# A change to a kernel

A Trainium2 kernel in raw Bass. Each change is traced through the code before it is run; then its result is given, and at the end why.

## The inputs

From the reference program:

~~~python
D_MODEL = 1024
BATCH = 1
SEQ = 1024
DEPTH = 1
CHUNK = 64
POOL_WIDTH = D_MODEL // 2
POOL_WINDOWS = (2, 4, 8, 16)
N_POOL_GROUPS = len(POOL_WINDOWS)
POOL_GROUP = POOL_WIDTH // N_POOL_GROUPS
ATTN_WIDTH = D_MODEL - POOL_WIDTH
HEAD_DIM = 64
N_HEADS = ATTN_WIDTH // HEAD_DIM
Q_BLOCK = 128
IN_WIDTH = POOL_WIDTH + 3 * ATTN_WIDTH + N_HEADS
N_EXPERTS = 32
TOP_K = 4
D_EXPERT = D_MODEL
SWIGLU_LIMIT = 7.0
SWIGLU_ALPHA = 1.702
EXPERT_BLOCK = 128
RMS_EPS = 1e-5
kernel_name = 'hybrid_pool_fox_moe_block'
_drawn_inputs = setup_inputs
def setup_inputs(seed: int = 0) -> dict:
    key = jax.random.key(seed)
    ks = jax.random.split(key, 16)
    f32 = jnp.float32
    L = DEPTH
    def nrm(k, shape, scale):
        return jax.random.normal(k, shape, f32) * scale
    return {
        'x': nrm(ks[0], (BATCH, SEQ, D_MODEL), 1.0),
        'g_mix': 1.0 + nrm(ks[1], (L, D_MODEL), 0.05),
        'w_in': nrm(ks[2], (L, D_MODEL, IN_WIDTH), D_MODEL ** -0.5),
        'b_forget': 2.0 + nrm(ks[3], (L, N_HEADS), 0.5),
        'w_pool': nrm(ks[4], (L, N_POOL_GROUPS, POOL_GROUP, POOL_GROUP), POOL_GROUP ** -0.5),
        'pool_scale': 1.0 + nrm(ks[5], (L, POOL_WIDTH), 0.1),
        'w_out': nrm(ks[6], (L, D_MODEL, D_MODEL), D_MODEL ** -0.5),
        'g_ffn': 1.0 + nrm(ks[7], (L, D_MODEL), 0.05),
        'w_router': nrm(ks[8], (L, D_MODEL, N_EXPERTS), D_MODEL ** -0.5),
        'b_router': nrm(ks[9], (L, N_EXPERTS), 0.01),
        'w_up': nrm(ks[10], (L, N_EXPERTS, D_MODEL, 2 * D_EXPERT), D_MODEL ** -0.5),
        'b_up': nrm(ks[11], (L, N_EXPERTS, 2 * D_EXPERT), 0.01),
        'w_down': nrm(ks[12], (L, N_EXPERTS, D_EXPERT, D_MODEL), D_EXPERT ** -0.5),
        'b_down': nrm(ks[13], (L, N_EXPERTS, D_MODEL), 0.01),
        'g_final': 1.0 + nrm(ks[14], (D_MODEL,), 0.05),
    }
def setup_inputs(seed=0):
    import zlib
    import numpy as np
    out = dict(_drawn_inputs(seed))
    spreads = {}
    factors = {'b_up': 8.0, 'b_down': 8.0}
    for name, (base, spread) in spreads.items():
        noise = np.random.default_rng([zlib.crc32(name.encode()), seed]).standard_normal(out[name].shape)
        drawn = base * np.exp(spread * noise) if base else spread * noise
        out[name] = __import__('jax').numpy.asarray(drawn.astype(out[name].dtype))
    for name, factor in factors.items():
        out[name] = (out[name] * factor).astype(out[name].dtype)
    return out
~~~

## The kernel

This version passes the check below. Parts that the changes do not touch are left out, as marked.

~~~python
from contextlib import ExitStack, nullcontext
import numpy as np
import concourse.bass as bass
from concourse import mybir
F32 = mybir.dt.float32
F32R = mybir.dt.float32r
BF16 = mybir.dt.bfloat16
I32 = mybir.dt.int32
U32 = mybir.dt.uint32
ALU = mybir.AluOpType
ACT = mybir.ActivationFunctionType
AX = mybir.AxisListType
P = 128
D = 1024
S = 1024
KT = D // P
NT = S // P
PW = 512
NG = 4
PAD = 16
AW = 512
HD = 64
NH = AW // HD
# ... lines 24 to 29 left out
CW = 512
NCH = 6
# ... lines 32 to 40 left out
U_PIECES = KT - NATIVE
AHEAD = 2
PIECES = U_PIECES + 4
SLOT = (0, 2, 1, 3, 0, 4, 1, 2, 0, 3, 1, 4)
class Map:
    def __init__(self, nc, at, end):
        self.nc, self.at, self.end = nc, at, end
    def take(self, name, shape, dt, at=None):
        size = 1
        for n in shape[1:]:
            size *= n
        size *= 2 if dt == BF16 else 4
        off = self.at if at is None else at
        if at is None:
            self.at += (size + 31) // 32 * 32
            assert self.at <= self.end, (name, self.at, self.end)
        return self.nc.alloc_sbuf_tensor_at(name, shape, dt, offset=off)
def build(nc, x, g_mix, w_in, b_forget, w_pool, pool_scale, w_out, g_ffn, w_router, b_router,
          w_up, b_up, w_down, b_down, g_final, ident_in, out):
    ctx = ExitStack()
    with ctx:
        def sem(name):
            return ctx.enter_context(nc.semaphore(name))
# ... lines 64 to 72 left out
        raw_at = keep.at
        raw = [keep.take(f"weights{i}", [P, KT, CW], F32) for i in range(NCH)]
        raw_r = [keep.take(f"weights{i}_r", [P, KT, CW], F32R, at=raw_at + 4 * KT * CW * i) for i in range(NCH)]
        yp_hi = keep.take("y_pool_hi", [P, 4, S], F32R, at=raw_at + 4 * KT * CW * 2)
        ya_hi = keep.take("y_attn_hi", [P, 4, S], F32R, at=raw_at + 4 * KT * CW * 3)
        h_rest = keep.take("h_t_rest", [P, KT, S], F32R, at=raw_at + 4 * KT * CW * 4)
        ident = keep.take("ident", [P, P], F32)
# ... lines 80 to 86 left out
        ps = ctx.enter_context(nc.psum_tensor("ps", [P, 8 * 512], F32))
        psum = [ps[:, i * 512:(i + 1) * 512] for i in range(8)]
# ... lines 89 to 115 left out
        QS = [m.take(f"q_stack{i}", [P, S], F32R) for i in range(2)]
        KS = [m.take(f"k_stack{i}", [P, S], F32R) for i in range(2)]
        maskb = m.take("mask", [P, P], BF16)
        s_on = sem("attn_consts")
# ... lines 120 to 133 left out
        u_at = m.at
# ... lines 135 to 137 left out
        pout = [m.take(f"pool_out{i}", [P, S], F32) for i in range(2)]
# ... lines 139 to 142 left out
        QK_ROWS = HD + 2
        QA = [m.take(f"q_and_ones{i}", [P, S], F32R, at=u_at + 4 * S * i) for i in range(2)]
        KA = [m.take(f"k_rest_and_neg_c{i}", [P, S], F32R, at=u_at + 4 * S * (2 + i)) for i in range(2)]
        VH = [m.take(f"v_head{i}", [P, NT, HD], F32, at=pout_at + 4 * NT * HD * i) for i in range(2)]
        wp = m.take("w_pool_sb", [P, NG, P], F32)
        wf = m.take("w_f", [P, KT, NH], F32)
        wf_r = m.take("w_f_rounded_and_rest", [P, KT, 32 + NH], F32R)
        psc = m.take("pool_scale_col", [P, NG], F32)
        bfc = m.take("b_forget_col", [NH, 1], F32)
# ... lines 152 to 157 left out
        N_V, N_U, N_Q, GRP = 0, NT, NT + 8, NT + 24
# ... lines 159 to 171 left out
        s_wf = sem("w_f_split")
        s_wi = [sem(f"w_in_landed{i}") for i in range(4)]
        s_wo = [sem(f"w_out_landed{i}") for i in range(2)]
        W_SLOT, HI_SLOT = (0, 2, 0, 2), (1, 3, 1, 3)
        s_g = sem("proj_group")
        s_ge = [sem("proj_even_evacuated"), sem("proj_odd_evacuated")]
        s_st = [sem(f"proj_stored{i}") for i in range(4)]
        s_qh = sem("qk_rounded")
# ... lines 180 to 186 stand in the diff
        s_fa = sem("forget_act")
        s_fx = sem("neg_log_f_done")
        s_nc = sem("neg_c_stored")
        s_rc = sem("rcount_set")
        s_uv = sem("pool_dve")
        s_pm = sem("pool_product")
        s_pe = sem("pool_evacuated")
        s_ps = [sem(f"pool_stored{i}") for i in range(2)]
# ... lines 195 to 197 left out
        count = 4
        for g in range(NG):
            count += (g + 1) + 3
            POOL_DONE.append(count)
        def quarter(t, q):
            return t[:, 2 * q:2 * q + 2, :]
        def load_qk(sp, h, s):
            q = bass.ds(h * HD, HD)
            for part in range(2):
                sp.dma_start(QS[s][part * HD:(part + 1) * HD].bitcast(F32), qk_d[0, part, q]).then_inc(s_ld[s], 16)
            for part in range(2):
                sp.dma_start(KS[s][part * HD:(part + 1) * HD].bitcast(F32), qk_d[1, 0, q]).then_inc(s_ld[s], 16)
            sp.dma_start(QA[s][0:HD].bitcast(F32), qk_d[0, 0, q]).then_inc(s_ld[s], 16)
            sp.dma_start(KA[s][0:HD].bitcast(F32), qk_d[1, 1, q]).then_inc(s_ld[s], 16)
            sp.dma_start(KA[s][HD:QK_ROWS].bitcast(F32), negc_d[bass.ds(h, 1)].rearrange("h a s -> (h a) s")).then_inc(s_ld[s], 16)
        def load_v(eng, h, s):
            q = bass.ds(h * HD, HD)
            eng.dma_start(VH[s][:], v_d[:, q].rearrange("(k p) d -> p k d", p=P)).then_inc(s_lv[s], 16)
        with nc.Block() as block:
            def w_round(act, c, q):
# ... lines 218 to 221 left out
                act.activation(quarter(raw_r[HI_SLOT[c]], q), quarter(raw[W_SLOT[c]], q), ACT.Copy).then_inc(s_va, 1)
            def w_rest(dve, c, q):
                dve.wait_ge(s_va, 4 * c + q + 1)
                dve.tensor_tensor(quarter(raw_r[W_SLOT[c]], q), quarter(raw[W_SLOT[c]], q),
                                  quarter(raw_r[HI_SLOT[c]], q).bitcast(F32), ALU.subtract).then_inc(s_vb, 1)
            def h_round(act, i):
                for b in range(2):
                    act.wait_ge(s_tr, 2 * i + b + 1)
                    act.activation(hT_r[:, 4 * b:4 * b + 4, i * P:(i + 1) * P],
                                   psum[4 + b][:].rearrange("p (k t) -> p k t", k=4), ACT.Copy).then_inc(s_hh, 1)
            def h_take_rest(dve, i):
                for b in range(2):
                    dve.wait_ge(s_hh, 2 * i + b + 1)
                    k, tok = slice(4 * b, 4 * b + 4), slice(i * P, (i + 1) * P)
                    dve.tensor_tensor(h_rest[:, k, tok], psum[4 + b][:].rearrange("p (k t) -> p k t", k=4),
                                      hT_r[:, k, tok].bitcast(F32), ALU.subtract).then_inc(s_hl, 1)
            def stored_before(slot):
                k = slot // 4
                return 16 * min(k, 2) + 32 * max(k - 2, 0)
            def store(sp, n):
                if n < N_U:
                    sp.wait_ge(s_ge[n % 2], n // 2 + 1)
                    sp.dma_start(v_d[n * P:(n + 1) * P, :], stage[n % 4][:]).then_inc(s_st[n % 4], 16)
# ... lines 245 to 248 left out
                sp.dma_start(qk_d[ft // 4, 0, rows, cols], stage_hi[n % 4][:].bitcast(F32)).then_inc(s_st[n % 4], 16)
                sp.wait_ge(s_ql, n - N_Q + 1)
                sp.dma_start(qk_d[ft // 4, 1, rows, cols], stage_lo[n % 4][:].bitcast(F32)).then_inc(s_st[n % 4], 16)
            @block.sync
            def _(sp):
                sp.dma_start(grow[0:1, :], g_mix).then_inc(s_c, 16)
                sp.dma_start(xt[0][:], x_rows[0:P, :]).then_inc(s_x[0], 16)
                sp.dma_start(ident[:], ident_in).then_inc(s_id, 16)
                sp.dma_start(xt[1][:], x_rows[P:2 * P, :]).then_inc(s_x[1], 16)
                for i in range(2, NT):
# ... lines 259 to 262 left out
                    if i == 3:
                        sp.dma_start(raw[W_SLOT[1]][:], pro_chunks[1]).then_inc(s_wi[1], 16)
                sp.dma_start(wf[:], cols(w_in0, PW + 3 * AW, NH)).then_inc(s_c2, 16)
# ... lines 266 to 272 left out
                sp.dma_start(raw[W_SLOT[2]][:], pro_chunks[2]).then_inc(s_wi[2], 16)
                sp.wait_ge(s_g, N_Q)
                sp.dma_start(raw[W_SLOT[3]][:], pro_chunks[3]).then_inc(s_wi[3], 16)
                for n in range(N_Q, GRP):
                    store(sp, n)
                    if n == N_Q + 12:
                        for slot in range(2):
                            sp.wait_ge(s_st[slot], stored_before(N_Q + slot + 4))
                        sp.wait_ge(s_on, 4)
# ... lines 282 to 286 left out
            def _(pool):
# ... lines 288 to 294 left out
                pool.memset(maskb[:], 0.0).then_inc(s_on, 1)
                pool.wait_ge(s_on, 1)
                pool.affine_select(out=maskb[:], in_=maskb[:], pattern=[[-1, P]], compare_op=ALU.is_ge,
                                   fill=NEG, base=0, channel_multiplier=1).then_inc(s_on, 1)
# ... lines 299 to 301 left out
                for s in range(2):
                    pool.wait_ge(s_on, 2 + s)
                    pool.memset(QA[s][HD:QK_ROWS].bitcast(F32), 1.0).then_inc(s_on, 1)
                pool.wait_ge(s_ps[0], 16 * NG // 2)
                pool.wait_ge(s_ps[1], 16 * NG // 2)
                for slot in range(4):
                    pool.wait_ge(s_st[slot], stored_before(8))
                for head in range(2):
                    load_v(pool, head, head)
            def evac(eng, n):
                eng.wait_ge(s_g, n + 1)
                if N_U <= n < N_Q:
                    g, half = divmod(n - N_U, 2)
                    if g >= 2:
                        eng.wait_ge(s_uv, POOL_DONE[g - 2])
                    dst = ubuf[g % 2][:, PAD + half * 512:PAD + half * 512 + 512]
                else:
                    if n >= 4:
                        eng.wait_ge(s_st[n % 4], stored_before(n))
                    dst = stage[n % 4][:]
                if n % 2 == 0:
                    eng.activation(dst, psum[n % 4][:], ACT.Copy).then_inc(s_ge[0], 1)
                else:
                    eng.tensor_copy(dst, psum[n % 4][:]).then_inc(s_ge[1], 1)
            def qk_scale(n):
                return HD ** -0.5 if n < N_Q + 8 else 1.0
            def qk_round(act, n):
                act.wait_ge(s_g, n + 1)
                act.wait_ge(s_st[n % 4], stored_before(n - 8))
# ... lines 331 to 336 left out
            def _(act):
# ... lines 338 to 404 left out
            def _(dve):
# ... lines 406 to 453 left out
                for g in range(NG):
# ... lines 455 to 460 left out
                    src, w = u, 1
                    for lev in range(g + 1):
                        dst = usum[lev % 2]
# ... lines 464 to 470 left out
                        src, w = dst, 2 * w
                    other = usum[(g + 1) % 2]
                    dve.wait_ge(s_uv, cnt)
                    dve.scalar_tensor_tensor(out=other[:, PAD:], in0=src[:, PAD:], scalar=1.0 / w,
                                             in1=u[:, PAD:], op0=ALU.mult, op1=ALU.subtract).then_inc(s_uv, 1)
                    cnt += 1
                    dve.wait_ge(s_uv, cnt)
                    dve.tensor_tensor(src[:, PAD:PAD + w - 1], src[:, PAD:PAD + w - 1], rc[:, 0:w - 1], ALU.mult).then_inc(s_uv, 1)
                    cnt += 1
                    dve.wait_ge(s_uv, cnt)
                    dve.tensor_tensor(other[:, PAD:PAD + w - 1], src[:, PAD:PAD + w - 1],
                                      u[:, PAD:PAD + w - 1], ALU.subtract).then_inc(s_uv, 1)
# ... lines 483 to 487 left out
                for n in range(N_Q, GRP):
# ... lines 489 to 494 left out
                    if n == N_Q + 8:
                        dve.wait_ge(s_nh, 1)
                        dve.tensor_tensor(ncl[:], negc[:], nch[:].bitcast(F32), ALU.subtract).then_inc(s_nl, 1)
            @block.tensor
            def _(pe):
# ... lines 500 to 562 left out
                def split_product(o, w, w_rest, half):
                    tok = slice(half * 512, half * 512 + 512)
# ... lines 565 to 570 left out
                for half in range(2):
                    pe.wait_ge(s_hl, 8 * half + 8)
                    tok = slice(half * 512, half * 512 + 512)
                    for k in range(KT):
                        pe.matmul(psum[6 + half][0:32 + NH, :], wf_r[:, k, :], hT_r[:, k, tok], start=(k == 0), stop=False)
                        last = pe.matmul(psum[6 + half][0:32 + NH, :], wf_r[:, k, :], h_rest[:, k, tok], start=False,
                                         stop=(k == KT - 1))
                    last.then_inc(s_f, 1)
                for n in range(N_U, GRP):
# ... lines 580 to 583 left out
                    w, rest, f = raw_r[HI_SLOT[c]], raw_r[W_SLOT[c]], slice(t * P, (t + 1) * P)
                    split_product(psum[n % 4][:], lambda k: w[:, k, f], lambda k: rest[:, k, f], half).then_inc(s_g, 1)
                    if half == 1 and n >= N_U + 5 and (n - N_U - 5) // 2 < NG:
                        pool_product((n - N_U - 5) // 2)
        m = phase()
        m.end = attn_end
        ya_at = m.at
        ya_lo = m.take("y_attn_lo", [P, 4, S], F32R)
        mix_at = m.at
        prb = [m.take(f"prob_big{i}", [P, S], F32) for i in range(2)]
# ... lines 594 to 601 stand in the diff
        rrs = m.take("row_sum_inv", [P, 16], F32)
        assert m.at <= pout_at
        m.at = pout_at + 4 * NT * HD * 2
# ... lines 605 to 635 stand in the diff
            return (pts if n % 2 else ptb)[n // 2 % 2]
        def logits_at(n):
            return psum[4] if n % 2 else psum2[n // 2 % 2]
        def banks_until(n):
            return 3 * (n // 2) + (3 if n % 2 else 2)
# ... lines 641 to 845 stand in the diff
        msk = m2.take("chosen", [P, NT, NE], BF16)
        ios = m2.take("iota_slot", [P, SLOTS], BF16)
        tok2 = m2.take("token_id", [P, NT, 2], BF16)
        m2 = Map(nc, mix_end + 4 * (4 * S + D), late_at)
        tri = m2.take("tri", [P, P], BF16)
        onb = m2.take("ones_b", [P, P], BF16)
        trif = m2.take("tri_f", [P, P], F32)
# ... lines 853 to 923 left out
        part = m.take("last_part", [NE, ITEMS], F32)
# ... lines 925 to 930 left out
        m.at, m.end = moe_at, late_at
# ... lines 932 to 957 left out
        m.at = yp_at
# ... lines 959 to 974 left out
        m.at = yp_at + 4 * 4 * S
# ... lines 976 to 980 left out
        BLK = (P, SLOTS - P)
# ... lines 982 to 1019 left out
        with nc.Block() as block:
            def class_ends(eng):
                return [eng.value_load(nit[0:1, c:c + 1], min_val=c + 2, max_val=MAX_ITEMS) for c in range(NCLS)]
            def last_item(eng):
                return eng.value_load(nit[0:1, NCLS:NCLS + 1], min_val=NCLS - 1, max_val=MAX_ITEMS)
            def by_width(eng, ends, narrow, item):
                last_narrow = eng.value_load(nit[0:1, NCLS + 1:], min_val=1, max_val=MAX_ITEMS)
                with eng.Fori(0, last_narrow) as i:
                    narrow(i, 1)
                with eng.Fori(last_narrow, ends[0]) as i:
                    narrow(i, 2)
                for w, first, last in zip(WIDTHS[1:], ends, ends[1:]):
                    with eng.Fori(first, last) as i:
                        item(i, w, 2)
            def before_last(eng, i, w, n_items):
                return eng.If(i + 1 < n_items) if w == WIDTHS[-1] else nullcontext()
            def x_evac(eng, i, parity, blocks=2):
                for r in range(parity, 4, 2):
                    eng.wait_ge(s_xt, 4 * i + r + 1)
                    for b in range(blocks):
                        dst = xg[:, 2 * r:2 * r + 2, b * P:b * P + BLK[b]]
                        src = psum[4 + r][:, 2 * b * P:2 * (b + 1) * P].rearrange("p (k t) -> p k t", k=2)[:, :, 0:BLK[b]]
                        if parity == 0:
                            last = eng.activation(dst, src, ACT.Copy)
                        else:
                            last = eng.tensor_copy(dst, src)
                    last.then_inc(s_xe[parity], 1)
            @block.sync
            def _(sp):
                for i in range(NT):
# ... lines 1050 to 1055 stand in the diff
                        for r in range(2):
                            sp.dma_start(bst[r * NE:(r + 1) * NE, :], b_up[0]).then_inc(s_dl, 16)
                            sp.dma_start(bst[(r + 2) * NE:(r + 3) * NE, 0:D], b_down[0]).then_inc(s_dl, 16)
                sp.wait_ge(s_ex, 3)
                sp.dma_start(h2g_d.rearrange("(i p) r -> p i r", p=P)[:, :, D:ROW], gall[:]).then_inc(s_gs, 16)
                sp.wait_ge(s_tb, 1)
                e0 = sp.value_load(tab[0:1, 0:1], min_val=0, max_val=NE - 1)
                for c in range(NCH):
# ... lines 1064 to 1067 left out
                    sp.dma_start(rows_of(raw[c], 2 if c < 4 else 4), narrow_chunk(e0, c)).then_inc(s_raw[c], 16)
                def next_chunks(i, narrow):
                    e = sp.value_load(tab[0:1, bass.ds(i + 1, 1)], min_val=0, max_val=NE - 1)
                    for c in range(NCH):
                        sp.wait_ge(s_pd, i * NCH + (c + 1))
                        if narrow:
                            sp.dma_start(rows_of(raw[c], 2 if c < 4 else 4), narrow_chunk(e, c)).then_inc(s_raw[c], 16)
                        else:
                            sp.dma_start(raw[c][:], item_chunk(e, c)).then_inc(s_raw[c], 16)
                with sp.Fori(0, last_narrow) as i:
                    next_chunks(i, True)
                with sp.Fori(last_narrow, n_items - 1) as i:
# ... lines 1080 to 1087 left out
                sp.dma_start(gfin[:], g_final.unsqueeze(0).to_broadcast([P, D])).then_inc(s_gf, 16)
# ... lines 1089 to 1092 left out
            def _(pool):
# ... lines 1094 to 1137 left out
                pool.sem_inc(s_sd, 1)
# ... lines 1139 to 1151 left out
                with pool.Fori(0, n_items - 1) as i:
# ... lines 1153 to 1161 left out
                    pool.sem_inc(s_sd, 1)
# ... lines 1163 to 1177 left out
            def _(act):
# ... lines 1179 to 1185 left out
                def h2_t(i, b):
# ... lines 1187 to 1189 left out
                    act.activation(h2t[i % 2][:, 4 * b:4 * b + 4, :], psum[4 + b][:].rearrange("p (k t) -> p k t", k=4),
                                   ACT.Copy).then_inc(s_te, 1)
                def h2_rows(i):
                    act.wait_ge(s_xi, i + 1)
                    act.activation(h2r[i % 4][:], h2r[i % 4][:], ACT.Copy, scale=rst2[:, i:i + 1]).then_inc(s_h2, 1)
# ... lines 1195 to 1256 left out
                def round_piece(i, j):
                    c, src = piece_of(raw, j)
# ... lines 1259 to 1363 left out
            def _(dve):
                step = [0]
                def done(ins):
# ... lines 1367 to 1423 left out
                count, over, rest = sm[:, 0:1], sm[:, 1:2], sm[:, 2:3]
# ... lines 1425 to 1529 left out
                def evac(i, w, c, e):
# ... lines 1531 to 1544 left out
                    dve.scalar_tensor_tensor(out=tm[:, :, 0:w], in0=ln_[:, :, 0:w], scalar=1.0 - LIMIT, in1=gl[:, :, 0:w],
                                             op0=ALU.max, op1=ALU.mult).then_inc(s_tm, 1)
                    dve.wait_ge(s_tm, 2 * i + part + 1)
                    dve.wait_ge(s_sg, 2 * i + part + 1)
                    dve.tensor_tensor(hid[:, 4 * part:4 * part + 4, 0:w], tm[:, :, 0:w], sg[:, :, 0:w],
                                      ALU.mult).then_inc(s_hf, 1)
                def gate_in(i):
# ... lines 1552 to 1555 left out
                    dve.tensor_copy(gn[:, 0:1], rows[0][:, bass.ds(e + D, 1)]).then_inc(s_gn, 2)
                def x_rest(i):
                    dve.wait_ge(s_xe[0], 2 * i + 1)
                    dve.tensor_tensor(xl[:, 0:4 - NATIVE, :], psum[4][:, NATIVE * P:].rearrange("p (k t) -> p k t", k=4 - NATIVE),
                                      xh[:, 0:4 - NATIVE, :].bitcast(F32), ALU.subtract).then_inc(s_xe[1], 1)
                    dve.wait_ge(s_xe[0], 2 * i + 2)
                    dve.tensor_tensor(xl[:, 4 - NATIVE:, :], psum[5][:].rearrange("p (k t) -> p k t", k=4),
                                      xh[:, 4 - NATIVE:, :].bitcast(F32), ALU.subtract).then_inc(s_xe[1], 1)
                def piece_rest(i, j):
# ... lines 1565 to 1568 left out
                    ins = dve.tensor_tensor(piece_of(raw_r, j)[1], piece_of(raw, j)[1], wh[SLOT[j]][:].bitcast(F32), ALU.subtract)
# ... lines 1570 to 1576 left out
                def hidden_rows(i, part):
                    dve.wait_ge(s_evd, 4 * i + 2 * part + 2)
                    dve.wait_ge(s_sg, 2 * i + part + 1)
                    dve.scalar_tensor_tensor(out=hdr[part][:], in0=psum[part][:], scalar=LIMIT, in1=lnr[:],
                                             op0=ALU.min, op1=ALU.mult).then_inc(s_tm, 1)
                    dve.wait_ge(s_tm, 2 * i + part + 1)
                    dve.scalar_tensor_tensor(out=hdr[part][:], in0=sgr[:], scalar=s7[:], in1=hdr[part][:],
                                             op0=ALU.min, op1=ALU.mult).then_inc(s_hf, 1)
                def hidden_t_rest(i, part):
                    dve.wait_ge(s_uh, 2 * i + part + 1)
                    h = slice(4 * part, 4 * part + 4)
                    dve.tensor_tensor(ul[:, h, :], psum[6 + part][:].rearrange("p (k t) -> p k t", k=4),
                                      uh[:, h, :].bitcast(F32), ALU.subtract).then_inc(s_ul, 1)
# ... lines 1590 to 1633 left out
                dve.tensor_copy(gn[:, 0:1], rows[0][:, bass.ds(e + D, 1)]).then_inc(s_gn, 1)
# ... lines 1635 to 1639 left out
                def item(i, w, blocks):
# ... lines 1641 to 1644 left out
                    dve.tensor_copy(selx[:], pme[:, bass.ds(e, 1)].to_broadcast([P, P])).then_inc(s_bs, 2)
# ... lines 1646 to 1667 left out
                def scaled_rows(dst, src, j):
                    dve.wait_ge(s_fa2, 2 * j + 2)
                    dve.reciprocal(fs[:, 2 * NT + 4 + j:2 * NT + 5 + j], fs[:, NT + 2 + j:NT + 3 + j]).then_inc(s_fo, 1)
                    dve.wait_ge(s_fo, 2 * j + 1)
                    dve.scalar_tensor_tensor(out=dst, in0=src, scalar=fs[:, 2 * NT + 4 + j:2 * NT + 5 + j],
                                             in1=gfin[:], op0=ALU.mult, op1=ALU.mult).then_inc(s_fo, 1)
# ... lines 1674 to 1679 left out
                dve.wait_ge(s_yx, 1)
                dve.tensor_tensor(yr[1][0:BLK[1], :], yr[1][0:BLK[1], :], arow[1][0:BLK[1], :], ALU.add).then_inc(s_fy, 1)
                for half in range(2):
                    dve.wait_ge(s_pd, last * NCH + (half + 5))
                    h = slice(half * 512, half * 512 + 512)
                    dve.scalar_tensor_tensor(out=yr[0][:, h], in0=psum[2 * half][:], scalar=gc[:, 0:1], in1=arow[0][:, h],
                                             op0=ALU.mult, op1=ALU.add).then_inc(s_fy, 1)
                for b in (1, 0):
# ... lines 1688 to 1694 stand in the diff
                        pe.wait_ge(s_ol, 3 * NH // 2)
                    if i >= 2:
                        pe.wait_ge(s_x2, 2 * (i - 2) + half + 1)
                    o = psum[2 * (i % 2) + half][:]
                    for k in range(KT):
                        hi = yp_hi[:, k, tok] if k < 4 else ya_hi[:, k - 4, tok]
                        lo = yp_lo[:, k, tok] if k < 4 else ya_lo[:, k - 4, tok]
                        pe.matmul(o, hi, raw_r[half][:, k, :], start=(k == 0), stop=False)
                        pe.matmul(o, hi, raw_r[4 + half][:, k, :], start=False, stop=False)
                        last = pe.matmul(o, lo, raw_r[half][:, k, :], start=False, stop=(k == KT - 1))
                        between(k)
                    last.then_inc(s_og, 1)
                def h2_transpose(i, k):
# ... lines 1708 to 1712 left out
                    last = pe.transpose(psum[4 + b][:, j * P:(j + 1) * P], h2r[i % 4][:, k * P:(k + 1) * P], ident[:])
                    if j == 3:
                        last.then_inc(s_tt, 1)
                def route(i, k):
                    if k == 0:
                        if i == 0:
                            pe.wait_ge(s_mc, 64)
# ... lines 1720 to 1810 left out
                def split_down(i, w, blocks, x_next):
# ... lines 1812 to 1829 left out
                    for c, part in ((4, 0), (5, 0), (4, 1), (5, 1)):
# ... lines 1831 to 1834 left out
                        if part == 1:
                            pe.matmul(o, selx[:], tb_r[:, (c - 4) * CW:(c - 3) * CW], start=False, stop=True).then_inc(s_pd, 1)
# ... lines 1837 to 1841 left out
                def narrow(i, blocks):
# ... lines 1843 to 1910 left out
                    def down_rounded(pair):
                        slot, part = SLOT[U_PIECES + pair], pair // 2
# ... lines 1913 to 1979 left out
def kernel(**inputs):
# ... lines 1981 to 1984 left out
    for name in _INS + ["identity"]:
        a = np.eye(P, dtype=np.float32) if name == "identity" else np.ascontiguousarray(inputs[name])
        arrays[f"in_{name}"] = a
        args.append(nc.dram_tensor(f"in_{name}", a.shape, mybir.dt.from_np(a.dtype), kind="ExternalInput").ap())
    args.append(nc.dram_tensor("out_0", (1, S, D), F32, kind="ExternalOutput").ap())
# ... lines 1990 to 1992 left out
~~~

## The check

Each version is built for the chip and then run in the instruction-level simulator with its race detector on. The run must end, and the outputs must be finite and agree with the reference within bounds. A version can fail by a data race, a semaphore race, a deadlock, NaN or inf, wrong values, a read of memory that it has not written, or a refusal by the build. The simulator fills memory that was never written with NaN and refuses most reads of bytes that still belong to an earlier tile.

## Change 1, to the kernel above

~~~diff
--- before.py
+++ after.py
@@ -180,7 +180,7 @@
         s_ql = sem("qk_rest_done")
         s_nh = sem("neg_c_rounded_done")
         s_nl = sem("neg_c_rest_done")
-        s_ld = [sem(f"head_landed{i}") for i in range(2)]
+        s_ld = [sem(f"head_landed{i}") for i in range(4)]
         s_lv = [sem(f"v_head_landed{i}") for i in range(2)]
         s_f = sem("forget_logits")
         s_fv = sem("forget_dve")
@@ -594,8 +594,8 @@
         prs = [m.take(f"prob_small{i}", [P, 512], F32) for i in range(2)]
         ptb = [m.take(f"prob_t_big{i}", [P, NT, P], F32) for i in range(2)]
         pts = [m.take(f"prob_t_small{i}", [P, NT // 2, P], F32) for i in range(2)]
-        ytok = m.take("y_attn_rows", [P, NT, 2 * HD], F32)
         assert m.at <= grow_at
+        late_head_at = m.at
         m.at = u_at + 4 * S * 4
         nmx = m.take("neg_max", [P, 16], F32)
         rsm = m.take("row_sum", [P, 16], F32)
@@ -605,31 +605,41 @@
         yp_at = m.at
         ypool = m.take("y_pool", [P, 4, S], F32)
         yp_lo = m.take("y_pool_lo", [P, 4, S], F32R, at=yp_at)
+        gfr_at = m.at
         gfr = m.take("g_ffn_row", [P, D], F32)
+        yinv = m.take("y_scale", [P, 2 * P], F32)
+        ysc = m.take("y_scaled", [P, 2, P], F32)
+        m.at = gfr_at + 4 * D
+        assert late_head_at + 4 * S * 3 <= u_at
+        for part, (tiles, name, dt) in enumerate(((QS, "q_stack", F32R), (KS, "k_stack", F32R), (QA, "q_and_ones", F32R),
+                                                  (KA, "k_rest_and_neg_c", F32R))):
+            tiles.append(m.take(f"{name}2", [P, S], dt, at=late_head_at + 4 * S * part if part < 3 else gfr_at))
+            tiles.append(m.take(f"{name}3", [P, S], dt, at=raw_at + 4 * KT * CW * (part // 2) + 4 * S * (2 + part % 2)))
         mix_end = m.at - 4 * (4 * S + D)
         s_mc = sem("mix_consts")
         s_oh = sem("out_proj_rounded")
         s_ol = sem("out_proj_rest_done")
-        QT = 2 * NT
+        TILES = NH * NT
         ORDER = (7, 0, 6, 1, 5, 2, 4, 3)
-        TB = 3 * NT
-        OUTER, INNER = 0, 1
+        HEAD_SLOT = (0, 1, 2, 3, 0, 1, 2, 0)
+        GROUPS = TILES // 4
         s_S = [sem("logits_big"), sem("logits_small")]
         s_nm = [sem("neg_max_big_done"), sem("neg_max_small_done")]
         s_P = [sem("exp_big_done"), sem("exp_small_done")]
         s_rr = sem("row_sum_inv_done")
         s_T = sem("prob_transposed")
-        s_E = [sem("pt_even_done"), sem("pt_odd_done")]
+        s_E = [sem("pt_even_done"), sem("pt_odd_done"), sem("pt_second_small_done")]
         s_O = sem("attn_product")
-        s_Oy = sem("y_rows_normed")
-        s_yT = [sem("y_outer_transposed"), sem("y_inner_transposed")]
-        s_yh = [sem("y_outer_rounded"), sem("y_inner_rounded")]
-        s_yl = [sem("y_outer_rest_done"), sem("y_inner_rest_done")]
-        P_AHEAD = (2, 1)
+        s_Re = sem("y_scale_copied")
+        s_y = sem("y_scaled_done")
+        s_yh = sem("y_rounded")
+        s_yl = sem("y_rest_done")
         def tile_of(n):
-            return n // NT % 2, ORDER[n % NT]
-        def nth(j, n):
-            return NT * j + n // 2 + 1
+            return n // 2 % 2, ORDER[2 * (n // 4 % 4) + n % 2]
+        def head_of(n):
+            return 2 * (n // 16) + n // 2 % 2
+        def head_loads(n):
+            return 112 * sum(HEAD_SLOT[h] == HEAD_SLOT[head_of(n)] for h in range(head_of(n) + 1))
         def prob(n):
             return (prs if n % 2 else prb)[n // 2 % 2]
         def prob_t(n):
@@ -641,205 +651,202 @@
         def banks(n):
             first, tiles = 3 * (n // 2) + 2 * (n % 2), tile_of(n)[1] + 1
             return [(first + b, 4 * b, min(4, tiles - 4 * b)) for b in range(1 if n % 2 else 2)]
-        def four_tiles(y, j, part):
-            pairs = y[:, bass.ds(j, 1), :].rearrange("p o (a b t) -> p (o a) b t", a=4, b=2)
-            return pairs[:, 0::3] if part == OUTER else pairs[:, 1:3]
-        def ahead(eng, j, n, step):
-            if n < QT:
-                step(j, n)
-            else:
-                with eng.If(j + 1 < NH // 2):
-                    step(j, n)
-        def before(j):
-            return nc.s_assert_within(j - 1, 0, NH // 2 - 2, skip_runtime_bounds_check_because="it runs only where j > 0")
+        def emptied(tb):
+            if tb % 2 == 0:
+                return s_E[0], tb // 2 + 1
+            if tb % 6 == 5:
+                return s_E[2], tb // 6 + 1
+            return s_E[1], 2 * (tb // 6) + (1 if tb % 6 == 1 else 2)
+        def two_tiles(y, g):
+            i = g % 4
+            return y[:, g // 4, :].rearrange("p (a t) -> p a t", t=P)[:, i:8 - i:7 - 2 * i, :]
         with nc.Block() as block:
             @block.sync
             def _(sp):
                 for slot in range(4):
                     sp.wait_ge(s_st[slot], stored_before(GRP - 8 + slot))
                 sp.dma_start(ypool[:], yp_d.rearrange("(g p) t -> p g t", p=P)).then_inc(s_mc, 16)
-                sp.dma_start(gfr[:], g_ffn.to_broadcast([P, D])).then_inc(s_mc, 16)
                 for half in range(2):
                     sp.dma_start(raw[4 + half][:], pro_chunks[4 + half]).then_inc(s_wo[half], 16)
-                with sp.Fori(0, NH // 2 - 1) as j:
-                    for s in range(2):
-                        sp.wait_ge(s_S[1], NT * j + NT // 2 * (s + 1))
-                        load_qk(sp, 2 * j + 2 + s, s)
+                for head in range(2, NH):
+                    if head >= 4:
+                        before = max(h for h in range(head) if HEAD_SLOT[h] == HEAD_SLOT[head])
+                        sp.wait_ge(s_S[1], 8 * (before // 2) + 7 + before % 2)
+                    load_qk(sp, head, HEAD_SLOT[head])
             @block.gpsimd
             def _(pool):
-                with pool.Fori(0, NH // 2 - 1) as j:
-                    for s in range(2):
-                        pool.wait_ge(s_O, QT * j + NT * (s + 1) + 4)
-                        load_v(pool, 2 * j + 2 + s, s)
-            def evac_pt(eng, j, n, parity):
+                for slot in range(4):
+                    pool.wait_ge(s_st[slot], stored_before(GRP - 8 + slot))
+                for s in range(2, 4):
+                    pool.wait_ge(s_on, 2 + s)
+                    pool.memset(QA[s][HD:QK_ROWS].bitcast(F32), 1.0).then_inc(s_on, 1)
+                for j in range(1, NH // 2):
+                    for h2 in range(2):
+                        pool.wait_ge(s_O, 8 * j)
+                        load_v(pool, 2 * j + h2, h2)
+            def evac_pt(eng, n, mine):
                 for tb, k0, blocks in banks(n):
-                    if tb % 2 != parity:
+                    done, count = emptied(tb)
+                    if done not in mine:
                         continue
-                    eng.wait_ge(s_T, TB * j + 6 + tb + 1)
-                    eng.wait_ge(s_O, QT * j + n + 1)
+                    eng.wait_ge(s_T, tb + 1)
+                    if n >= 4:
+                        eng.wait_ge(s_O, 2 * (n // 4) - 1 + n % 2)
                     dst = prob_t(n)[:, k0:k0 + blocks, :]
-                    src = psum[5 + parity][:, 0:blocks * P].rearrange("p (k t) -> p k t", t=P)
-                    if parity == 0:
-                        eng.activation(dst, src, ACT.Copy).then_inc(s_E[0], 1)
+                    src = psum[5 + tb % 2][:, 0:blocks * P].rearrange("p (k t) -> p k t", t=P)
+                    if done is s_E[1]:
+                        eng.tensor_copy(dst, src).then_inc(done, 1)
                     else:
-                        eng.tensor_copy(dst, src).then_inc(s_E[1], 1)
+                        eng.activation(dst, src, ACT.Copy).then_inc(done, 1)
             @block.scalar
             def _(act):
-                act.sem_inc(s_P[0], P_AHEAD[0])
-                act.sem_inc(s_P[1], P_AHEAD[1])
-                act.sem_inc(s_E[0], 1)
-                def exp(j, n):
-                    w, c = (tile_of(n)[1] + 1) * P, n % QT
-                    act.wait_ge(s_nm[n % 2], nth(j, n))
-                    act.wait_ge(s_T, TB * j + 6 + banks_until(n - 4))
+                def exp(n):
+                    w, c = (tile_of(n)[1] + 1) * P, n % 16
+                    act.wait_ge(s_nm[n % 2], n // 2 + 1)
+                    if n >= 4:
+                        act.wait_ge(s_T, banks_until(n - 4))
                     act.activation(prob(n)[:, 0:w], logits_at(n)[:, 0:w], ACT.Exp, bias=nmx[:, c:c + 1],
                                    accum_out=rsm[:, c:c + 1]).then_inc(s_P[n % 2], 1)
-                def round_y(j, part):
-                    act.wait_ge(s_yT[part], j + 1)
-                    act.activation(four_tiles(ya_hi, j, part), psum[5 + part][:].rearrange("p (a b t) -> p a b t", a=2, b=2),
-                                   ACT.Copy).then_inc(s_yh[part], 1)
-                exp(0, 0)
-                exp(0, 1)
-                with act.Fori(0, NH // 2) as j:
-                    for n in range(QT):
-                        if n == 1:
-                            with act.If(j > 0):
-                                round_y(before(j), INNER)
-                        if n == QT - 1:
-                            round_y(j, OUTER)
-                        evac_pt(act, j, n, 0)
-                        ahead(act, j, n + 2, exp)
-                        if n == 5:
-                            act.wait_ge(s_mc, 32)
-                            act.activation(yp_hi[:, bass.ds(j, 1), :], ypool[:, bass.ds(j, 1), :], ACT.Copy).then_inc(s_oh, 1)
-                        if n in (9, 13):
-                            half = (n - 9) // 4
-                            act.wait_ge(s_wo[half], 16)
-                            q = bass.ds(j * 2, 2)
-                            act.activation(raw_r[half][:, q, :], raw[4 + half][:, q, :], ACT.Copy).then_inc(s_oh, 1)
-                round_y(NH // 2 - 1, INNER)
+                def copy_scale(g):
+                    act.wait_ge(s_O, 2 * g + 2)
+                    act.activation(yinv[:], psum[7][:, 2 * P:], ACT.Copy).then_inc(s_Re, 1)
+                def round_y(g):
+                    act.wait_ge(s_y, g + 1)
+                    act.activation(two_tiles(ya_hi, g), ysc[:], ACT.Copy).then_inc(s_yh, 1)
+                exp(0)
+                exp(1)
+                for n in range(TILES):
+                    g, j = n // 4, n // 16
+                    evac_pt(act, n, (s_E[0], s_E[2]))
+                    if n + 2 < TILES:
+                        exp(n + 2)
+                    if n % 4 == 0 and g >= 1:
+                        copy_scale(g - 1)
+                    if n % 4 == 2 and g >= 1:
+                        round_y(g - 1)
+                    if n % 16 == 6:
+                        act.wait_ge(s_mc, 16)
+                        act.activation(yp_hi[:, j, :], ypool[:, j, :], ACT.Copy).then_inc(s_oh, 1)
+                    if n % 16 in (10, 14):
+                        half = (n % 16 - 10) // 4
+                        if j == 2 and half == 0:
+                            act.wait_ge(s_S[1], 16)
+                        act.wait_ge(s_wo[half], 16)
+                        q = slice(2 * j, 2 * j + 2)
+                        act.activation(raw_r[half][:, q, :], raw[4 + half][:, q, :], ACT.Copy).then_inc(s_oh, 1)
+                copy_scale(GROUPS - 1)
+                round_y(GROUPS - 1)
             @block.vector
             def _(dve):
-                dve.sem_inc(s_E[1], 1)
-                dve.sem_inc(s_yl[OUTER], 1)
-                dve.sem_inc(s_yl[INNER], 1)
-                dve.sem_inc(s_Oy, 1)
-                def neg_max(j, n):
-                    w, c = (tile_of(n)[1] + 1) * P, n % QT
-                    dve.wait_ge(s_S[n % 2], nth(j, n))
+                def neg_max(n):
+                    w, c = (tile_of(n)[1] + 1) * P, n % 16
+                    dve.wait_ge(s_S[n % 2], n // 2 + 1)
                     dve.tensor_reduce(nmx[:, c:c + 1], logits_at(n)[:, 0:w], AX.X, ALU.max,
                                       negate=True).then_inc(s_nm[n % 2], 1)
-                def sum_inv(j, n):
-                    dve.wait_ge(s_P[n % 2], nth(j, n) + P_AHEAD[n % 2])
-                    dve.reciprocal(rrs[:, n:n + 1], rsm[:, n:n + 1]).then_inc(s_rr, 1)
-                def y_rows(j, n):
-                    h2, qi = tile_of(n)
-                    dve.wait_ge(s_O, QT * j + n + 5)
-                    dve.wait_ge(s_rr, QT * j + n + 1)
-                    dve.tensor_scalar(ytok[:, qi, h2 * HD:(h2 + 1) * HD], psum[7][:, 0:HD], rrs[:, n:n + 1], None,
-                                      ALU.mult).then_inc(s_Oy, 1)
-                def rest_y(j, part):
-                    dve.wait_ge(s_yh[part], j + 1)
-                    dve.tensor_tensor(four_tiles(ya_lo, j, part), psum[5 + part][:].rearrange("p (a b t) -> p a b t", a=2, b=2),
-                                      four_tiles(ya_hi, j, part).bitcast(F32), ALU.subtract).then_inc(s_yl[part], 1)
+                def sum_inv(n):
+                    c = n % 16
+                    dve.wait_ge(s_P[n % 2], n // 2 + 1)
+                    dve.reciprocal(rrs[:, c:c + 1], rsm[:, c:c + 1]).then_inc(s_rr, 1)
+                def scale_y(g):
+                    dve.wait_ge(s_Re, g + 1)
+                    if g >= 1:
+                        dve.wait_ge(s_yl, g)
+                    dve.tensor_tensor(ysc[:], psum[7][:, 0:2 * P].rearrange("p (a t) -> p a t", t=P),
+                                      yinv[:].rearrange("p (a t) -> p a t", t=P), ALU.mult).then_inc(s_y, 1)
+                def rest_y(g):
+                    dve.wait_ge(s_yh, g + 1)
+                    dve.tensor_tensor(two_tiles(ya_lo, g), ysc[:], two_tiles(ya_hi, g).bitcast(F32),
+                                      ALU.subtract).then_inc(s_yl, 1)
                 for n in (0, 1, 2):
-                    neg_max(0, n)
-                with dve.Fori(0, NH // 2) as j:
-                    for n in range(QT):
-                        evac_pt(dve, j, n, 1)
-                        if n == 1:
-                            with dve.If(j > 0):
-                                rest_y(before(j), INNER)
-                        if n == QT - 1:
-                            rest_y(j, OUTER)
-                        sum_inv(j, n)
-                        if n % 2 == 0:
-                            if n >= 1:
-                                y_rows(j, n - 1)
-                            ahead(dve, j, n + 4, neg_max)
-                        else:
-                            ahead(dve, j, n + 2, neg_max)
-                            y_rows(j, n - 1)
-                        if n == 7:
-                            dve.wait_ge(s_oh, 3 * j + 1)
-                            dve.tensor_tensor(yp_lo[:, bass.ds(j, 1), :], ypool[:, bass.ds(j, 1), :],
-                                              yp_hi[:, bass.ds(j, 1), :].bitcast(F32), ALU.subtract).then_inc(s_ol, 1)
-                        if n in (11, 15):
-                            half = (n - 11) // 4
-                            dve.wait_ge(s_oh, 3 * j + half + 2)
-                            q = bass.ds(j * 2, 2)
-                            dve.tensor_tensor(raw_r[4 + half][:, q, :], raw[4 + half][:, q, :],
-                                              raw_r[half][:, q, :].bitcast(F32), ALU.subtract).then_inc(s_ol, 1)
-                        if n == QT - 1:
-                            y_rows(j, n)
-                rest_y(NH // 2 - 1, INNER)
+                    neg_max(n)
+                for n in range(TILES):
+                    g, j = n // 4, n // 16
+                    evac_pt(dve, n, (s_E[1],))
+                    sum_inv(n)
+                    ahead = n + (2 if n % 2 else 4)
+                    if ahead < TILES:
+                        neg_max(ahead)
+                    if n % 4 == 1 and g >= 1:
+                        scale_y(g - 1)
+                    if n % 4 == 3 and g >= 1:
+                        rest_y(g - 1)
+                    if n % 16 == 7:
+                        dve.wait_ge(s_oh, 3 * j + 1)
+                        dve.tensor_tensor(yp_lo[:, j, :], ypool[:, j, :], yp_hi[:, j, :].bitcast(F32),
+                                          ALU.subtract).then_inc(s_ol, 1)
+                    if n % 16 in (11, 15):
+                        half = (n % 16 - 11) // 4
+                        dve.wait_ge(s_oh, 3 * j + half + 2)
+                        q = slice(2 * j, 2 * j + 2)
+                        dve.tensor_tensor(raw_r[4 + half][:, q, :], raw[4 + half][:, q, :],
+                                          raw_r[half][:, q, :].bitcast(F32), ALU.subtract).then_inc(s_ol, 1)
+                scale_y(GROUPS - 1)
+                rest_y(GROUPS - 1)
             @block.tensor
             def _(pe):
-                pe.sem_inc(s_T, 6)
-                pe.sem_inc(s_O, 4)
                 pe.wait_ge(s_on, 4)
-                def logits(j, n):
-                    h2, qi = tile_of(n)
-                    if n % NT == 0:
-                        pe.wait_ge(s_ld[h2], 112 * j + 112 * (n // QT + 1))
-                    pe.wait_ge(s_P[n % 2], nth(j, n))
+                def logits(n):
+                    (h2, qi), s = tile_of(n), HEAD_SLOT[head_of(n)]
+                    if n % 16 in (0, 2):
+                        if n == 16:
+                            pe.wait_ge(s_on, 6)
+                        pe.wait_ge(s_ld[s], head_loads(n))
+                    free = n // 2 - (0 if n % 2 else 1)
+                    if free >= 1:
+                        pe.wait_ge(s_P[n % 2], free)
                     w, o = (qi + 1) * P, logits_at(n)
                     for c0 in range(0, w, 512):
                         c1 = min(c0 + 512, w)
                         keys, q = slice(c0, max(c1, c0 + 256)), slice(qi * P, (qi + 1) * P)
-                        pe.matmul(o[:, keys], QS[h2][:, q], KS[h2][:, keys], start=True, stop=False)
-                        pe.matmul(o[:, keys], QA[h2][0:QK_ROWS, q], KA[h2][0:QK_ROWS, keys],
+                        pe.matmul(o[:, keys], QS[s][:, q], KS[s][:, keys], start=True, stop=False)
+                        pe.matmul(o[:, keys], QA[s][0:QK_ROWS, q], KA[s][0:QK_ROWS, keys],
                                   start=False, stop=c1 < w)
                     pe.matmul(o[:, w - P:w], identb[:], maskb[:], start=False, stop=True).then_inc(s_S[n % 2], 1)
-                def transposes(j, n):
-                    pe.wait_ge(s_P[n % 2], nth(j, n) + P_AHEAD[n % 2])
+                def transposes(n):
+                    pe.wait_ge(s_P[n % 2], n // 2 + 1)
                     for tb, k0, blocks in banks(n):
-                        pe.wait_ge(s_E[tb % 2], TB // 2 * j + tb // 2 + 1)
-                        if tb == 0:
-                            pe.wait_ge(s_yl[OUTER], j + 1)
-                        if tb == 3:
-                            pe.wait_ge(s_yl[INNER], j + 1)
+                        if tb >= 2:
+                            pe.wait_ge(*emptied(tb - 2))
                         for b in range(blocks):
                             last = pe.transpose(psum[5 + tb % 2][:, b * P:(b + 1) * P],
                                                 prob(n)[:, (k0 + b) * P:(k0 + b + 1) * P], ident[:])
                         last.then_inc(s_T, 1)
-                def product(j, n):
-                    h2, qi = tile_of(n)
-                    for e in range(2):
-                        pe.wait_ge(s_E[e], TB // 2 * j + 1 + (banks_until(n) + 1 - e) // 2)
-                    pe.wait_ge(s_Oy, QT * j + n + 1)
-                    if n % NT == 0:
-                        pe.wait_ge(s_lv[h2], 16 * j + 16)
+                def spread_scale(g):
+                    pe.wait_ge(s_rr, 4 * g + 4)
+                    if g >= 1:
+                        pe.wait_ge(s_y, g)
+                    for kind in (0, 1):
+                        for h2 in range(2):
+                            n = 4 * g + 2 * h2 + kind
+                            c = (3 - kind) * P
+                            pe.matmul(psum[7][h2 * HD:(h2 + 1) * HD, c:c + P],
+                                      rrs[:, n % 16:n % 16 + 1].to_broadcast([P, HD]), ident[:], start=True, stop=True)
+                def product(g, kind):
+                    first = 4 * g + kind
+                    for n in (first, first + 2):
+                        for tb, _, _ in banks(n):
+                            pe.wait_ge(*emptied(tb))
+                    if g % 4 == 0 and kind == 0:
+                        for h2 in range(2):
+                            pe.wait_ge(s_lv[h2], 16 * (g // 4 + 1))
+                    qi = tile_of(first)[1]
+                    c = (1 - kind) * P
                     for k in range(qi + 1):
-                        last = pe.matmul(psum[7][:, 0:HD], prob_t(n)[:, k, :], VH[h2][:, k, :], start=(k == 0), stop=(k == qi))
+                        for h2 in range(2):
+                            last = pe.matmul(psum[7][h2 * HD:(h2 + 1) * HD, c:c + P], VH[h2][:, k, :],
+                                             prob_t(first + 2 * h2)[:, k, :], start=(k == 0), stop=(k == qi))
                     last.then_inc(s_O, 1)
-                def y_outer(j):
-                    pe.wait_ge(s_E[0], TB // 2 * j + TB // 2 + 1)
-                    pe.wait_ge(s_Oy, QT * j + 13)
-                    for b, t in enumerate((0, 1, 6, 7)):
-                        last = pe.transpose(psum[5][:, b * P:(b + 1) * P], ytok[:, t, :], ident[:])
-                    last.then_inc(s_yT[OUTER], 1)
-                def y_inner(j, evacuated):
-                    pe.wait_ge(s_E[1], evacuated)
-                    pe.wait_ge(s_Oy, QT * j + QT + 1)
-                    for b, t in enumerate((2, 3, 4, 5)):
-                        last = pe.transpose(psum[6][:, b * P:(b + 1) * P], ytok[:, t, :], ident[:])
-                    last.then_inc(s_yT[INNER], 1)
                 for n in (0, 1, 2):
-                    logits(0, n)
-                with pe.Fori(0, NH // 2) as j:
-                    for n in range(QT):
-                        if n == 1:
-                            with pe.If(j > 0):
-                                y_inner(before(j), TB // 2 * j + 2)
-                        if n == QT - 1:
-                            y_outer(j)
-                        transposes(j, n)
-                        ahead(pe, j, n + (2 if n % 2 else 4), logits)
-                        if n >= 1:
-                            product(j, n - 1)
-                    product(j, QT - 1)
-                y_inner(NH // 2 - 1, TB // 2 * (NH // 2) + 1)
+                    logits(n)
+                for n in range(TILES):
+                    transposes(n)
+                    ahead = n + (2 if n % 2 else 4)
+                    if ahead < TILES:
+                        logits(ahead)
+                    if n % 4 == 3:
+                        spread_scale(n // 4)
+                        product(n // 4, 0)
+                        product(n // 4, 1)
         m = Map(nc, mix_at, mix_end)
         late_at = end - 2 * (NT * NE + SLOTS + 2 * NT)
         m2 = Map(nc, late_at, end)
@@ -1050,6 +1057,8 @@
                     if i >= 2:
                         sp.wait_ge(s_x2, 2 * (i - 1))
                     sp.dma_start(xr[i % 2][:], x_rows[i * P:(i + 1) * P, :]).then_inc(s_xr[i % 2], 16)
+                    if i == 0:
+                        sp.dma_start(gfr[:], g_ffn.to_broadcast([P, D])).then_inc(s_mc, 16)
                     if i == 1:
                         sp.dma_start(wr[:], w_router[0].rearrange("(k p) e -> p k e", p=P)).then_inc(s_mc, 16)
                         sp.dma_start(brr[:], b_router.to_broadcast([P, NE])).then_inc(s_mc, 16)
@@ -1688,7 +1697,7 @@
                     scaled_rows(yr[b][:], yr[b][:], NT + 1 - b)
             @block.tensor
             def _(pe):
-                pe.wait_ge(s_mc, 32)
+                pe.wait_ge(s_yl, GROUPS)
                 def out_proj(i, half, between):
                     tok = slice(i * P, (i + 1) * P)
                     if i == 0:
~~~

### Trace

1. Hunks in order.
- `s_ld` grows to 4.
- `ytok` goes; `late_head_at` marks its address.
- `yinv`, `ysc` taken after `gfr`; QS, KS, QA, KA gain slots 2 (at `late_head_at`, KA at `gfr_at`) and 3 (inside `raw[0]`, `raw[1]`); new `HEAD_SLOT`, `s_E[2]`, `s_Re`, `s_y`, single `s_yh`, `s_yl`; new `tile_of`, `head_of`, `head_loads`.
- Attention block unrolled over 64 tiles; `psum[7]` holds two products and two scale blocks; pool memsets QA[2], QA[3].
- `gfr` load moves to the next block.
- PE there waits `s_yl >= GROUPS` in place of `s_mc >= 32`.

2. Indexing. n=0..3: heads 0,0,1,1, qi 7,0,7,0. n=60..63: heads 6,6,7,7, qi 4,3,4,3. Even n has 5 to 8 key tiles (two banks), odd n at most 4. `two_tiles` for i=0 is `0:8:7` = tiles 0,7; i=3 is `3:5:1` = 3,4. `product` puts kind 0 (big qi) at column P, kind 1 at column 0; `spread_scale` puts them at 3P and 2P. So `ysc[:,0]` is the small tile, and `yinv[:,0:P]` its scale. The orders match. The scale matmul gives out[d,t] = rrs[t], constant over d, as a transposed y needs.

3. Head loads. Seven DMAs of 16 make 112. Slots by head: 0,1,2,3,0,1,2,0. `head_loads` gives head 4: 224, head 6: 224, head 7: 336. Head 7 waits `s_S[1] >= 8*2+7+0 = 23`; head 4's last odd tile is n=45, count 23; its last even tile n=44 is issued at loop step 40, before n=45 (step 43). The PSUM page of the Trainium skill states that matmuls complete in program order, so both reads are over. Head 5: 8, tile n=15. Head 7's increments cannot mix into the wait for 224, since they follow head 4's logits. Head 7's logits start at n=50 (step 46), after n=45: no cycle.

4. Slot 3 aliasing. QS3, KS3 lie at bytes 8192 to 16384 of `raw[0]`, QA3, KA3 in the same range of `raw[1]`: k rows 4 to 7. ACT writes `raw_r[half][:, 2j:2j+2]`; j=0,1 touch rows 0 to 3 only. At j=2, half 0, `act.wait_ge(s_S[1], 16)` is tile n=31, head 3's last, issued after n=30. That wait also precedes half 1 in ACT's queue. Slot 3 is never reloaded. QA rows 64:66 come from the pool memsets, `s_on` 4→5→6, and PE waits 6 at n=16. The pool's waits `2 + s` = 4, 5 chain them. What lay at `late_head_at` in the earlier phase is in lines left out; the block boundary separates the phases' compute, and the waits on `s_st` that SP and the pool take first in the new block cover SP's earlier stores.

5. Space. `m.at = gfr_at + 4*D` is restored, so `mix_end` = `yp_at`, unchanged. `yinv` (1 KiB) and `ysc` (1 KiB) sit past `gfr`, at `mix_end + 4*(4*S+D)`, where `tri`, `onb`, `trif` start in the next phase. The bound `attn_end` and the assert `late_head_at + 12288 <= u_at` rest on left-out sizes; `ytok` used 4096 of that gap. No total can be formed.

6. `emptied`. Per group tb mod 6: 0,1 (n0), 2 (n1), 3,4 (n2), 5 (n3). Evens: ACT, `s_E[0]`; 1,3: DVE, counts 2g+1, 2g+2; 5: ACT, `s_E[2]` g+1. Bank is 5+tb%2, and transposes wait `emptied(tb-2)`, the same bank's previous reader. `evac_pt` at n=4 waits `s_O >= 1` (product(0,0) read `ptb[0]`, `ptb[1]`); n=5 waits 2; n=63 waits 30 = product(14,1). Correct buffers.

7. exp and logits. exp(n) waits `s_T >= banks_until(n-4)`: n=4 gives 2, tile 0's transposes, the readers of `prb[0]`. logits(4): free=1, exp(0) released `psum2[0]`; logits(3): free=1, exp(1) released `psum[4]`. `nmx` column reuse at n+16 follows logits(n+16), which follows exp(n+12). `rsm[c]` rewritten by exp(n+16): its `neg_max(n+16)` is later in DVE's queue than `sum_inv(n)`, with a semaphore to ACT. `rrs[c]` rewritten by `sum_inv(n+16)`: DVE passed `scale_y(g)`, which waited `s_Re`, behind `s_O`, behind spread_scale(g). Closed.

8. Bank 7. Written-bits: spread_scale's four `start=True, stop=True` matmuls finish first. In `product`, h2=0 writes partitions 0:64, h2=1 64:128; the PSUM page states that a first matmul clears bits over the bank only on the quadrants it writes, so the interleaved groups are independent. product(g,1) clears bits after product(g,0) is complete; data stays. All use full-K operands, so no row-tile clash. Readers: `copy_scale(g)` waits `s_O >= 2g+2`; `scale_y(g)` waits `s_Re >= g+1`; spread_scale(g+1) waits `s_y >= g+1`. Three engines use the bank strictly in turn.

9. `yinv`, `ysc`. copy_scale(g+1) overwrites `yinv` after `s_O >= 2g+4`, behind PE's `s_y >= g+1`. `scale_y(g)` overwrites `ysc` after `s_yl >= g`, itself behind `s_yh`, so both readers are done. `scale_y` has one PSUM input; `rest_y` has two SBUF inputs from partition 0.

10. Deadlock? PE at step 3 needs `s_rr >= 4`: DVE step 3 runs `sum_inv(3)` after evac (tile 2's tb 3 at step 2), needing exp(3), issued at ACT step 1 after logits(3) (PE step 1). Products need tb 5, ACT step 3. ACT's exp(5) there needs logits(5), issued before spread_scale. ACT step 4: evac(4) waits `s_T >= 7`, after products; exp(6) needs `neg_max(6)` (DVE step 2, logits(6) PE step 2); copy_scale(0). DVE step 5 scale_y(0), ACT step 6 round_y(0), DVE step 7 rest_y(0), PE step 7 needs `s_y >= 1` only. No cycle. Last group: trailing copy_scale, scale_y, round_y, rest_y bring `s_yl` to 16.

11. V loads. `s_O >= 8j` is the end of pair j-1's products; PE waits `s_lv >= 16*(j+1)` at g=4j. One DMA per semaphore in flight.

12. `s_mc`. In the attention block only `ypool` increments: 16, matching ACT's wait. In the next block `gfr`, `wr`, `brr` bring it to 64, matching `route`'s unchanged `s_mc >= 64`. The question: who reads `gfr`, and with which wait? Formerly it had landed a block earlier, with 32 meaning `ypool` plus `gfr`. Now it is in flight alongside `wr` and `brr`. `h2_rows` on ACT applies only `rst2` to `h2r` after `s_xi`, and its reader of `gfr` is in left-out lines that the diff leaves untouched. A wait of 64 there closes it; 32 could be met by other DMAs; none leaves a race. The printed lines do not decide. The write over KA2 is behind the block boundary.

13. New operands in the attention block: a step-0 broadcast as stationary fp32 operand, and fp32 matmul output from partition 64. The Trainium skill says the output's start partition sets the column tile; on a step-0 stationary operand it does not say.

14. Weighing. Every printed wait matches its count and every alias has its guard; the riskiest printed access, slot 3 inside `raw[0]`/`raw[1]`, is closed by `act.wait_ge(s_S[1], 16)`. Open points are the unseen `gfr` reader, then the build's space asserts and the broadcast operand. No printed line shows a fault, so the forecast is a pass, with a race on `gfr` the likeliest alternative.

Verdict before the run: it passes the check (chance of passing: 57 in 100).

### Result

The version passed the check. It also gave the right result on a Trainium2 chip.

## Why change 1 passed

A near version failed with a data race:

~~~text
PsumBankConflict: PSUM bank conflict (core 0): Activation READ(ps) and the earlier PE WRITE(ps) both use PSUM bank 7, partitions 0-31, and nothing orders them: the earlier instruction is PE instruction #936 and engine Activation is only synchronized with PE instructions through #925.
Prior Instruction I-2835 :  PE Matmult out=[dt.float32@ps_set+3712:[[4096, 64], [1, 128]]] in=[dt.float32@prob_t_big0_1729_set+640:[[1024, 128], [1, 128]], dt.float32@v_head0_107_set+320:[[512, 128], [1, 64]]] start_tensor_calc=False stop_tensor_calc=False tile_size=(128, 64) tile_position=(0, 0) 
[cut]
~~~

From that version to this one (the hunks that bear on the fault; one other is left out):

~~~diff
--- before.py
+++ after.py
@@ -631,5 +631,4 @@
         s_E = [sem("pt_even_done"), sem("pt_odd_done"), sem("pt_second_small_done")]
         s_O = sem("attn_product")
-        s_Ri = sem("y_scale_spread")
         s_Re = sem("y_scale_copied")
         s_y = sem("y_scaled_done")
@@ -710,5 +709,5 @@
                                    accum_out=rsm[:, c:c + 1]).then_inc(s_P[n % 2], 1)
                 def copy_scale(g):
-                    act.wait_ge(s_Ri, g + 1)
+                    act.wait_ge(s_O, 2 * g + 2)
                     act.activation(yinv[:], psum[7][:, 2 * P:], ACT.Copy).then_inc(s_Re, 1)
                 def round_y(g):
@@ -722,8 +721,8 @@
                     if n + 2 < TILES:
                         exp(n + 2)
-                    if n % 4 == 1 and g >= 1:
+                    if n % 4 == 0 and g >= 1:
+                        copy_scale(g - 1)
+                    if n % 4 == 2 and g >= 1:
                         round_y(g - 1)
-                    if n % 4 == 3:
-                        copy_scale(g)
                     if n % 16 == 6:
                         act.wait_ge(s_mc, 16)
@@ -736,4 +735,5 @@
                         q = slice(2 * j, 2 * j + 2)
                         act.activation(raw_r[half][:, q, :], raw[4 + half][:, q, :], ACT.Copy).then_inc(s_oh, 1)
+                copy_scale(GROUPS - 1)
                 round_y(GROUPS - 1)
             @block.vector
@@ -750,5 +750,6 @@
                 def scale_y(g):
                     dve.wait_ge(s_Re, g + 1)
-                    dve.wait_ge(s_O, 2 * g + 2)
+                    if g >= 1:
+                        dve.wait_ge(s_yl, g)
                     dve.tensor_tensor(ysc[:], psum[7][:, 0:2 * P].rearrange("p (a t) -> p a t", t=P),
                                       yinv[:].rearrange("p (a t) -> p a t", t=P), ALU.mult).then_inc(s_y, 1)
@@ -819,7 +820,6 @@
                             n = 4 * g + 2 * h2 + kind
                             c = (3 - kind) * P
-                            last = pe.matmul(psum[7][h2 * HD:(h2 + 1) * HD, c:c + P],
-                                             rrs[:, n % 16:n % 16 + 1].to_broadcast([P, HD]), ident[:], start=True, stop=True)
-                    last.then_inc(s_Ri, 1)
+                            pe.matmul(psum[7][h2 * HD:(h2 + 1) * HD, c:c + P],
+                                      rrs[:, n % 16:n % 16 + 1].to_broadcast([P, HD]), ident[:], start=True, stop=True)
                 def product(g, kind):
                     first = 4 * g + kind
~~~

The tightest place is `psum[7]`. The change puts two scale blocks (columns 256 to 511) and two products (columns 0 to 255) in this one bank, and PE, ACT and DVE all use it. The deciding rule is on the Trainium skill's page "PSUM — Partial Sum Buffer": two engines on one bank and 32-partition quadrant collide even at disjoint columns. The message also judges by bank.

In the near version `copy_scale` waited `act.wait_ge(s_Ri, g + 1)`, raised by the last `spread_scale` matmul. ACT could then read columns 256 onward while PE ran on into `product`. The prior instruction in the message writes at offset 3712 = 7*512 + 128, from `prob_t_big0` and `v_head0`: a matmul of `product(g, 0)`, h2=0. The ACT read is not printed, but `copy_scale` is ACT's only printed read of bank 7 in this block, and the numbers fit it. The prior matmul has k=5 (640 = 5*128, 320 = 5*64), so it is the eleventh matmul of `product(g, 0)`. Instruction #936 is eleven after #925, which puts #925 at the last `spread_scale` matmul, the one that raised `s_Ri`.

This version waits `act.wait_ge(s_O, 2 * g + 2)`. Each `product` adds 1, so 2g+2 is the last matmul of `product(g, 1)`, and matmuls complete in program order. `scale_y` follows through `dve.wait_ge(s_Re, g + 1)`, and `spread_scale(g + 1)` through `pe.wait_ge(s_y, g)`, there g+1. The three engines take the bank in turn.

The trace in hindsight. Step 8 decided it: it followed bank 7 from `s_O >= 2g+2` through `s_Re` to `s_y`. Step 14 ranked slot 3 as the riskiest access; the near run points to bank 7.

Step 10 is false in "PE step 7 needs `s_y >= 1` only": `spread_scale(1)` also waits `s_rr >= 8`, and the products wait on `emptied(tb)` for tb 6 to 11. No cycle follows.

Steps 4, 5 and 12 rested on left-out lines. The build settles the space asserts and the broadcast operand (steps 5, 13), and the chip run gave right values with that operand. The simulator reported no race on `gfr` (step 12); its reader's wait is still unprinted.

To carry over. When a change packs several matmul results into one PSUM bank, check that each ACT or DVE read waits for the last PE write to that bank and quadrant, not just the write of its own columns, and that PE's next write there waits for every reader.
